# A change to a kernel

A Trainium2 kernel in raw Bass. Each change is traced through the code before it is run; then its result is given, and at the end why.

## The inputs

From the reference program:

~~~python
D_MODEL = 2048
BATCH = 1
SEQ = 256
DEPTH = 1
GDN_HEADS = 8
GDN_HEAD_DIM = 128
GDN_WIDTH = GDN_HEADS * GDN_HEAD_DIM
GDN_CONV = 4
GDN_CHUNK = 64
MOBA_HEADS = 8
MOBA_HEAD_DIM = 128
MOBA_WIDTH = MOBA_HEADS * MOBA_HEAD_DIM
MOBA_BLOCK = 256
MOBA_TOPK = 3
MOBA_Q_CHUNK = 16
REL_BUCKETS = 32
REL_MAX_DIST = 2048
D_FF = ((8 * D_MODEL // 3 + 255) // 256) * 256
PROJ_SPLITS = (GDN_WIDTH,) * 4 + (GDN_HEADS,) * 2 + (MOBA_WIDTH,) * 3 + (D_MODEL,) * 2
D_PROJ = sum(PROJ_SPLITS)
RMS_EPS = 1e-6
NEG_INF = -1e30
DEPTH_2 = 2
N_A = DEPTH_2 // 2
N_B = DEPTH_2 - N_A
A_QK_DIM = 128
A_V_DIM = 2 * A_QK_DIM
A_HEADS = D_MODEL // A_V_DIM
A_WIDTH = A_HEADS * A_V_DIM
B_HEAD_DIM = 128
B_HEADS = D_MODEL // B_HEAD_DIM
B_WIDTH = B_HEADS * B_HEAD_DIM
BLOCK = 128
NEG = -1e30
EPS = 1e-5
DN_ALPHA = (2.0 * DEPTH_2) ** 0.25
DN_BETA = (8.0 * DEPTH_2) ** -0.25
_drawn_inputs = setup_inputs
def setup_inputs(seed=0):
    out = dict(first_inputs(seed))
    for name, value in second_inputs(seed + 1).items():
        if name != "x":
            out[name + "_2"] = value
    return out
def setup_inputs(seed=0):
    import zlib
    import numpy as np
    out = dict(_drawn_inputs(seed))
    spreads = {}
    factors = {'q_norm_w': 4.722,
     'k_norm_w': 4.987,
     'b_mod_2': 5.634,
     'a_lam_q2_2': 2.698,
     'a_lam_k2_2': 8.0,
     'a_subln_g_2': 8.0,
     'kv_b_mod_2': 8.0}
    for name, (base, spread) in spreads.items():
        noise = np.random.default_rng([zlib.crc32(name.encode()), seed]).standard_normal(out[name].shape)
        drawn = base * np.exp(spread * noise) if base else spread * noise
        out[name] = __import__('jax').numpy.asarray(drawn.astype(out[name].dtype))
    for name, factor in factors.items():
        out[name] = (out[name] * factor).astype(out[name].dtype)
    return out
~~~

## The kernel

This version passes the check below. Parts that the changes do not touch are left out, as marked.

~~~python
import math
from contextlib import ExitStack
import numpy as np
import concourse.bass as bass
from concourse import mybir
F32 = mybir.dt.float32
F32R = mybir.dt.float32r
ALU = mybir.AluOpType
ACT = mybir.ActivationFunctionType
AX = mybir.AxisListType
ds = bass.ds
P = 128
T = 256
HALVES = T // P
D = 2048
KD = D // P
H1 = 8
DH = 128
# ... lines 19 to 24 left out
COLS = 512
RING = 4
RMS_EPS = 1e-6
EPS = 1e-5
NEG = -1e30
# ... lines 30 to 33 left out
BUCKETS, MAX_DIST = 32, 2048
IDENT, ONES, CAUSAL, DIST = 0, 128, 256, 384
KEEP_W = 640
FLIP, INCL, LEVELS, RESET, ONEHOT = 0, 128, 256, 1024, 1280
EARLY_W = 1792
LEVEL_SIZES = [1, 2, 4, 8, 16, 32]
MIX_W, FFN_W, CONV_W = 0, 16, 32
QN_W, KN_W, C_VEC, B_MOD = 128, 129, 130, 146
# ... lines 42 to 44 left out
def shape_constants():
# ... lines 46 to 53 left out
    early = np.zeros((P, EARLY_W), np.float32)
# ... lines 55 to 68 left out
class Chain:
    def __init__(self, engine, sem):
        self.engine, self.sem, self.n = engine, sem, 0
    def inc(self, ins):
        ins.then_inc(self.sem, 1)
        self.n = self.n + 1
    def wait(self):
        self.engine.wait_ge(self.sem, self.n)
    def link(self, ins):
        self.inc(ins)
        self.wait()
def block_kernel(nc, x, norm_mix_w, w_in, conv_w, a_log, dt_bias, gdn_o_norm_w, q_norm_w, k_norm_w,
# ... lines 81 to 85 left out
    with ctx:
        at = [16512]
        def place(name, shape, dtype, offset=None):
            nbytes = 4 * int(np.prod(shape[1:]))
            if offset is None:
                offset = at[0]
# ... lines 92 to 100 left out
        small = place("small", [P, 512], F32)
# ... lines 102 to 107 left out
        def slot(name, n, shape, dtype=F32, extra=0):
            return place(name, shape, dtype, region + n * K8 + extra)
        conv_out = slot("conv_out", 0, [P, 3 * H1, T])
# ... lines 111 to 117 left out
        early = slot("early", 14, [P, EARLY_W], extra=0)
# ... lines 119 to 121 left out
        sq = slot("sq", 7, [P, 4, 512])
# ... lines 123 to 132 left out
        gates8 = slot("gates8", 12, [P, 5, T])
        g_rows32 = slot("g_rows32", 12, [P, T], extra=5 * T * 4)
        onorm_bc = slot("onorm_bc", 12, [P, DH], extra=6 * T * 4)
        v_new = half_slot("v_new", 0, [P, HALVES, HG, DH])
# ... lines 137 to 139 left out
        u_gdn = half_slot("u_gdn", 7, [P, HALVES, HG, DH])
        w_t = [slot(f"w_t{g}", 1, [P, HG, T], extra=g * K8 // 2) for g in range(2)]
        inv = [slot(f"inv{g}", 2, [P, HALVES, HG, P], extra=g * K8 // 2) for g in range(2)]
        o_gdn = slot("o_gdn", 13, [P, HALVES, H1, DH])
        z_sb = half_slot("z_sb", 3, [P, HALVES, W1])
        o_sq = slot("o_sq", 7, [P, H1, DH])
# ... lines 146 to 152 stand in the diff
        probs = slot("probs", 11, [P, 4, 3 * P], extra=2048)
        probs_t = slot("probs_t", 12, [P, 2, 3 * P])
        yb_hi = slot("yb_hi", 4, [P, H1, T], F32R)
        yb_lo = slot("yb_lo", 7, [P, H1, T], F32R)
        gates = slot("gates", 0, [P, HALVES, 2 * D])
# ... lines 158 to 160 left out
        hid_lo = slot("hid_lo", 0, [P, KF, T], F32R, extra=KF * T * 4)
# ... lines 162 to 186 left out
        SS, RR, GCOL, BB, EGL, NEGA, ALOG, DTB = 0, 32, 64, 128, 144, 176, 177, 178
        E6, E5, QNS, BFC, MX, SUM, RCP, LAM, RELB, FCOL, CACT = (
            179, 180, 181, 182, 192, 256, 320, 384, 400, 416, 448)
        c_act = small[:, CACT:CACT + KD]
        def sm(col, n=1, p0=0, p1=P):
            return small[p0:p1, col:col + n]
        def over_free(ap, n):
            return ap.unsqueeze(2).broadcast_to([ap.shape[0], ap.shape[1], n])
        def over_heads(ap, n):
            return ap.unsqueeze(1).broadcast_to([ap.shape[0], n, ap.shape[1]])
        ident = keep[:, IDENT:IDENT + P]
        ones = keep[:, ONES:ONES + P]
        bank = [ctx.enter_context(nc.psum_tensor(f"bank{b}", [P, COLS], F32)) for b in range(8)]
        acc = (bank[0:2], bank[2:4])
        TURN, SPARE, MODB = 4, 6, 7
        spill = nc.dram_tensor("spill", (T, 8 * W1), F32).ap()
        gate_scr = nc.dram_tensor("gate_scr", (32, T), F32).ap()
        rel_scr = nc.dram_tensor("rel_scr", (H1, 512), F32).ap()
        f_scr = nc.dram_tensor("f_scr", (H3, T), F32).ap()
        mods = nc.dram_tensor("mods", (MOD_COLS // P, P), F32).ap()
        SPILL_Z, SPILL_QKV, SPILL_GATES = 0, W1, 4 * W1
# ... lines 208 to 226 left out
        def halves(ap2d):
            return ap2d.rearrange("(h p) c -> p h c", p=P)
# ... lines 229 to 233 left out
        turned, turn_hi, turn_free = sem("turned"), sem("turn_hi"), sem("turn_free")
# ... lines 235 to 239 left out
        def signal(name):
            if name not in S:
                S[name] = sem(name)
            return S[name]
# ... lines 244 to 255 left out
        products, unit0, body0, turn0, mod0, cut0 = {}, 0, 0, 0, 0, 0
        for name, bodies, units, turns in PLAN:
# ... lines 258 to 276 left out
        def rest(slots):
            for _ in range(slots):
                yield
# ... lines 280 to 282 left out
        def _(sp):
            loads = signal("vectors_in")
            sp.dma_start(keep[:], keep_const).then_inc(signal("keep_in"), 16)
            sp.dma_start(xs[:], halves(x[0])).then_inc(signal("x_in"), 16)
            for dst, src in vector_rows():
                sp.dma_start(dst, src).then_inc(loads, 16)
            sp.dma_start(early[:], early_const).then_inc(signal("early_in"), 16)
            sp.dma_start(ws_raw[:], w_in[0][:, 4 * W1:4 * W1 + 2 * H1].rearrange("(t p) n -> p t n", p=P)).then_inc(
                signal("ws_in"), 16)
            def load(pr, i, j, w, pair, col):
                if not (isinstance(i, int) and pr.unit0 + i * pr.units + j < RING):
                    sp.wait_ge(lo_done, i * pr.units + (pr.unit0 + j - RING + 1))
                src = w[2 * P * pair:2 * P * (pair + 1), ds(col, COLS)].rearrange("(t p) n -> p t n", p=P)
                sp.dma_start(raw[:, j % RING], src).then_inc(w_landed[j % RING], 16)
# ... lines 297 to 374 left out
        def _(pe):
            def turn(n, src):
                if not isinstance(n, int) or n >= 2:
                    pe.wait_ge(turn_free, n - 1)
# ... lines 379 to 383 left out
            def turn_all(n0, pairs, block_of):
                for q in range(pairs):
                    def src(f, th, q=q):
# ... lines 387 to 389 left out
            def turn_stage(pr, i, x):
                pe.wait_ge(drained[x], i * 2 + 2 * (pr.body0 + 1))
                first = pr.turn0 + (2 * x if pr.turns == 4 else 0)
                for q in range(2):
                    def src(f, th, q=q):
# ... lines 395 to 415 left out
            def mod_reduce(n):
                pe.wait_ge(gemv_step, n * KD + KD)
                pe.matmul(bank[MODB][0:1, :], ones[:, 0:1], gemv_sum[:], start=True, stop=True).then_inc(mod_sum, 1)
# ... lines 419 to 453 left out
            pe.wait_ge(turn_free, 8)
# ... lines 455 to 463 left out
            pr = products["qkv"]
            turned_body("qkv", 0, u_hi, u_lo)
            with pe.Fori(1, pr.bodies) as i:
                turned_body("qkv", i, u_hi, u_lo)
            def four_heads(dst, lhs, rhs, th):
                for h in range(HG):
# ... lines 470 to 495 stand in the diff
                        pe.wait_ge(signal("kv_turn_used"), 4 * hg + g - 1)
                    for h in range(HG):
                        b = conv_out[:, (1 + g // 2) * H1 + HG * hg + h, th * P:(th + 1) * P]
                        ins = pe.transpose(bank[4 + g % 2][:, h * P:(h + 1) * P], b, ident)
                    ins.then_inc(signal("kv_turned"), 1)
                    yield
                yield
                def kq(b, first, th):
                    tok = slice(th * P, (th + 1) * P)
                    for h in range(HG):
                        ins = pe.matmul(bank[b][:, h * P:(h + 1) * P], conv_out[:, H1 + HG * hg + h, tok],
                                        conv_out[:, first + HG * hg + h, tok], start=True, stop=True)
                    return ins
                pe.wait_ge(signal("kv_turn_used"), 4 * hg + 4)
                kq(4, H1, 0)
                kq(5, 0, 0).then_inc(signal("kq"), 1)
# ... lines 512 to 518 stand in the diff
                kq(4, 0, 1).then_inc(signal("kq"), 1)
                yield from rest(3)
                pe.wait_ge(signal("inv_first"), 2 * hg + 2)
                pe.wait_ge(signal("kq_used"), 4 * hg + 4)
                for th in range(HALVES):
                    for h in range(HG):
                        ins = pe.transpose(bank[5 + th][:, h * P:(h + 1) * P], inv_t[:, th, h], ident)
                    ins.then_inc(signal("inv_turned"), 1)
                yield from rest(2)
# ... lines 528 to 562 left out
                for n in range(T // CHUNK):
# ... lines 564 to 583 left out
                    if n == 2:
                        pe.wait_ge(signal("o_copied"), 2 * hg + 1)
# ... lines 586 to 592 left out
                    ins.then_inc(signal("o_sum"), 1)
# ... lines 594 to 596 left out
            for i in range(pr.bodies):
                def due(j, i=i):
                    if i == 0 and j == 3:
                        turn_stage(products["qkv"], products["qkv"].bodies - 1, 1)
                    next(mixer, None)
                plain_body("spill", i, u_hi, u_lo, due)
            for _ in mixer:
                pass
            pe.wait_ge(signal("o_copied"), 4)
            pe.wait_ge(signal("ya_ready"), HALVES)
            pr = products["branch"]
            turn_all(pr.ahead0, H1 // 2, lambda f, th: o_gdn[:, th, f])
# ... lines 609 to 616 stand in the diff
            pe.wait_ge(signal("bias_in"), 16)
            flip = early[:, FLIP:FLIP + P]
            def moba_scores(h):
                if h >= 2:
                    pe.wait_ge(signal("b_exp"), h - 1)
                b = bank[h % 2]
                for o, q, keys, bias in ((b[:, 0:P], 0, P, bias_b[:, h, P:T]), (b[:, P:3 * P], 1, T, bias_b[:, h])):
                    pe.matmul(o, qk_t[:, h, q * P:(q + 1) * P], qk_t[:, H1 + h, 0:keys], start=True, stop=False)
                    ins = pe.matmul(o, flip, bias, start=False, stop=True)
# ... lines 626 to 635 left out
            for h in range(H1):
# ... lines 637 to 644 left out
                pe.matmul(b[:, P:T], qkv_b[:, 1, 2 * H1 + h], pt[:, T:3 * P], start=False, stop=True).then_inc(
# ... lines 646 to 660 left out
            pe.wait_ge(turn_free, pr.turn0 + pr.bodies * pr.turns)
# ... lines 662 to 665 left out
            pe.wait_ge(turn_free, pr.turn0)
# ... lines 667 to 677 left out
            pe.wait_ge(turn_free, pr.turn0 + pr.bodies * pr.turns)
            plain("down", hid_hi, hid_lo)
            def modulated(name, n):
                pr = products[name]
                if n < 2:
                    pe.wait_ge(signal("mod_rows_in"), 16 * (n + 1))
                    r0, r1 = ((0, 48), (48, 128))[n]
                    pe.transpose(bank[SPARE][:, 0:r1 - r0], mod_rows[0:r1 - r0, :], ident[0:r1 - r0, 0:r1 - r0]).then_inc(
# ... lines 686 to 692 left out
                pe.wait_ge(turn_free, pr.turn0)
# ... lines 694 to 721 left out
            def gate_product(name, p, queries, width, parts):
                pr = products[name]
                for i in range(pr.bodies):
                    def due(j, i=i):
# ... lines 726 to 731 left out
                        for h in heads_at(p, slot, 4):
                            if h == 0:
                                pe.wait_ge(turn_free, pr.ahead0)
# ... lines 735 to 739 left out
            def second_out(name, block_of, n):
# ... lines 741 to 744 left out
                pe.wait_ge(turn_free, pr.turn0)
                plain(name, s_hi, s_lo)
            modulated("v2", 0)
            pe.matmul(bank[SPARE][:, 128:130], ones, small[:, LAM:LAM + 2], start=True, stop=True).then_inc(
# ... lines 749 to 781 left out
        def _(act):
            own = Chain(act, act_own)
            def split(pr, i, j):
                n0 = pr.unit0 + RING + j
                s = j % RING
                act.wait_ge(w_landed[s], i * (4 * pr.units) + 16 * (n0 // RING + 1))
                act.wait_ge(w_used, i * pr.units + (n0 - RING + 1))
# ... lines 789 to 829 left out
            def root(n, src, dst, scale, eps_col, what):
                act.activation(dst, src, ACT.Sqrt, bias=sm(eps_col, 1), scale=scale).then_inc(signal(what), 1)
# ... lines 832 to 834 left out
            own.wait()
# ... lines 836 to 847 left out
            def silu_conv(i, q):
                pr = products["qkv"]
                act.wait_ge(turn_free, i * 4 + (pr.turn0 + q + 1))
                blk = conv_out[:, ds(i * H1 + 2 * q, 2)]
                act.activation(blk, blk, ACT.Silu).then_inc(signal("silu_done"), 1)
# ... lines 853 to 867 left out
            def spill_drain(pr, i, x):
# ... lines 869 to 872 left out
                func = ACT.Silu if first < SPILL_QKV else ACT.Copy if first < SPILL_GATES else ACT.Sigmoid
# ... lines 874 to 876 left out
                act.dma_start(halves(spill[:, first:first + COLS]), stage[:, x]).then_inc(out_sem, 16)
            hd = slice(32, 32 + H1)
            four = "p (h c) -> p h c"
            def delta_net():
                act.wait_ge(signal("logits"), 1)
# ... lines 882 to 924 stand in the diff
                rows_of = slice(HG * hg, HG * hg + HG)
                act.dma_start(g_rows[:], bc_rows(gate_scr[H1:2 * H1][rows_of], HG)).then_inc(signal("g_in"), 16)
                act.dma_start(beta_rows[:], bc_rows(gate_scr[0:H1][rows_of], HG)).then_inc(signal("beta_in"), 16)
            def delta_group(hg):
                act.wait_ge(signal("g_in"), 16 * (hg + 1))
                if hg:
                    act.wait_ge(signal("q_decayed"), hg)
                    act.wait_ge(signal("o_sum"), 4 * hg)
                act.activation(exp_g[:], g_rows[:], ACT.Exp)
                act.activation(small[:, EGL + 16 * hg:EGL + 16 * hg + 16].rearrange("p (h n) -> p h n", h=HG),
                               g_rows[:, :, CHUNK - 1:T:CHUNK], ACT.Exp).then_inc(signal("exp_g"), 1)
                yield
                for th in range(HALVES):
                    act.wait_ge(signal("decay_arg"), 2 * hg + th + 1)
                    act.activation(decay[:, th], decay[:, th], ACT.Exp).then_inc(signal("decay_exp"), 1)
# ... lines 940 to 960 left out
                else:
                    act.wait_ge(signal("u_sum"), 4)
                    act.wait_ge(signal("spilledA"), 16)
                    act.wait_ge(signal("spilledB"), 16)
                    act.dma_start(z_sb[:], halves(spill[:, SPILL_Z:SPILL_Z + W1])).then_inc(signal("z_in"), 16)
                    act.dma_start(onorm_bc[:], bc_vector(gdn_o_norm_w[0])).then_inc(signal("onorm_in"), 16)
                yield from rest(6)
                for th in range(HALVES):
                    act.wait_ge(signal("o_sum"), 4 * hg + 2 * th + 2)
                    act.copy(o_gdn[:, th, HG * hg:HG * hg + HG], bank[6][:].rearrange(four, h=HG)).then_inc(
                        signal("o_copied"), 1)
                    yield from rest(6 if th == 0 else 1)
            pr = products["spill"]
            mixer = delta_net()
            for i in range(pr.bodies):
                def between(j, i=i):
                    if i == 0:
                        silu_before(j, products["qkv"].bodies - 1)
                    next(mixer, None)
                body("spill", i, spill_drain, between)
            for _ in mixer:
                pass
# ... lines 983 to 1007 stand in the diff
                act.activation(qk_t[:, 2 * q:2 * q + 2], bank[TURN + (n0 + q) % 2][:].rearrange("p (f t) -> p f t", f=2),
                               ACT.Copy, scale=sm(QNS) if q < H1 // 2 else cols[:, KN_W:KN_W + 1]).then_inc(turn_free, 1)
            def exps(p, a, src, dst):
                act.wait_ge(signal(p + "_max"), a + 1)
                c = 2 * a
                act.activation(dst[:, 0:P], src[:, 0:P], ACT.Exp, bias=sm(MX + c), accum_out=sm(SUM + c))
                act.activation(dst[:, P:3 * P], src[:, P:3 * P], ACT.Exp, bias=sm(MX + c + 1),
                               accum_out=sm(SUM + c + 1)).then_inc(signal(p + "_exp"), 1)
# ... lines 1016 to 1020 left out
            def yb_high(h):
                act.wait_ge(signal("b_out"), h + 1)
                act.copy(yb_hi[:, h], bank[TURN + h % 2][:, 0:T]).then_inc(signal("yb_high"), 1)
            for h in range(H1):
                exps("b", h, bank[h % 2], probs[:, h % 4])
                if h >= 1:
                    copy_turned("b", h - 1, probs_t)
                if h >= 2:
                    yb_high(h - 2)
            copy_turned("b", H1 - 1, probs_t)
            yb_high(H1 - 2)
            yb_high(H1 - 1)
            act.wait_ge(signal("yb_done"), H1)
            act.dma_start(gates[:], halves(spill[:, SPILL_GATES:8 * W1])).then_inc(signal("gates_in"), 16)
            def mixed_high(j, i):
                if j == 2:
                    his_of_stage(products["branch"], i, 0, mix_hi)
            body("branch", 0, nothing)
            with act.Fori(1, pr.bodies) as i:
                body("branch", i, nothing, lambda j: mixed_high(j, i - 1))
            mixed_high(2, pr.bodies - 1)
            with act.Fori(0, products["w_out"].bodies) as i:
# ... lines 1043 to 1046 left out
            for th in range(HALVES):
                own.inc(act.activation(xn2[:, th], xs[:, th], ACT.Square, accum_out=sm(SS + th)))
            own.wait()
# ... lines 1050 to 1075 left out
            def out_of_turn(pr, i, q, dst, scale):
                act.wait_ge(turned, i * 4 + (pr.turn0 + q + 1))
                act.activation(dst[:, ds(i * 8 + 2 * q, 2)], bank[TURN + q % 2][:].rearrange("p (f t) -> p f t", f=2),
                               ACT.Copy, scale=scale).then_inc(turn_free, 1)
# ... lines 1080 to 1126 left out
            def gate_product(name, p, queries, width, parts):
                pr = products[name]
                for i in range(pr.bodies):
                    def between(j, i=i):
# ... lines 1131 to 1139 left out
                        for h in heads_at(p, slot, 7):
# ... lines 1141 to 1146 left out
                            if p == "d":
                                own.wait()
# ... lines 1149 to 1152 left out
            act.activation(sm(LAM, 2), bank[SPARE][:, 128:130], ACT.Exp).then_inc(signal("lam_exp"), 1)
# ... lines 1154 to 1170 left out
            act.activation(zf_sb[0:H3, 0], zf_sb[0:H3, 0], ACT.Ln, bias=1.0).then_inc(signal("forget_log"), 1)
# ... lines 1172 to 1183 left out
        def _(dve):
# ... lines 1185 to 1202 left out
            def lo_of_turn(n, parity, dst, hi, scale_col=None):
# ... lines 1204 to 1213 left out
                ins.then_inc(turn_free, 1)
            def los_of_stage(pr, i, x, dst, hi):
                for q in range(2):
                    at_ = ds(i * 4 + 2 * q, 2)
                    lo_of_turn(i * pr.turns + (pr.cut0 + q), q, dst[:, at_], hi[:, at_])
            def normed_rows(n, dst, src):
                dve.wait_ge(signal("root_x"), n)
                own.link(dve.reciprocal(sm(RR, HALVES), sm(RR, HALVES)))
                for th in range(HALVES):
                    dve.tensor_scalar(dst[:, th], src[:, th], sm(RR + th), None, ALU.mult).then_inc(signal("xn_ready"), 1)
# ... lines 1224 to 1248 left out
            def conv_pair(pr, i, q):
# ... lines 1250 to 1252 left out
                for tap in range(TAPS - 1, -1, -1):
                    s = TAPS - 1 - tap
                    for f in range(2):
                        src = b[:, f * T:(f + 1) * T]
# ... lines 1257 to 1265 left out
                ins.then_inc(turn_free, 1)
# ... lines 1267 to 1284 left out
            hd = slice(32, 32 + H1)
            four = "p (h c) -> p h c"
            def delta_net():
                logits = bank[SPARE][hd, 0:T]
                dve.wait_ge(signal("logits"), 1)
                dve.tensor_scalar(gates8[hd, 0], logits, sm(DTB, 1, 32, 40), 0.0, ALU.add, ALU.min).then_inc(
                    signal("logits_read"), 1)
                dve.tensor_scalar(gates8[hd, 1], logits, sm(DTB, 1, 32, 40), 0.0, ALU.add, ALU.max).then_inc(
                    signal("logits_read"), 1)
                dve.wait_ge(signal("logits_read"), 2)
                dve.tensor_tensor(gates8[hd, 0], gates8[hd, 0], gates8[hd, 1], ALU.subtract).then_inc(signal("softplus_arg"), 1)
                yield from rest(2)
                dve.wait_ge(signal("softplus_log"), 1)
                own.link(dve.tensor_tensor(gates8[hd, 1], gates8[hd, 1], gates8[hd, 0], ALU.add))
                own.link(dve.tensor_scalar(gates8[hd, 1], gates8[hd, 1], sm(NEGA, 1, 32, 40), -1.0, ALU.mult, ALU.mult))
                dve.wait_ge(signal("early_in"), 16)
                own.link(dve.tensor_tensor_scan(gates8[hd, 2], early[hd, RESET:RESET + T], gates8[hd, 1], 0.0, ALU.mult, ALU.add))
                by_chunk = gates8[hd, 2].rearrange("h (n c) -> h n c", c=CHUNK)
# ... lines 1303 to 1339 stand in the diff
            def delta_group(hg):
                own.wait()
                dve.wait_ge(signal("g_in"), 16 * (hg + 1))
                if hg:
                    dve.wait_ge(signal("o_sum"), 4 * hg)
                for th in range(HALVES):
                    own.link(dve.tensor_tensor(decay[:, th], g_rows[:, :, th * P:(th + 1) * P],
                                               over_free(per_token(th, 1, hg), P), ALU.subtract))
# ... lines 1348 to 1366 left out
                for th in range(HALVES):
                    yield
                    own.wait()
# ... lines 1370 to 1382 left out
                for th in range(HALVES):
                    own.link(level(0, th))
                    dve.tensor_tensor(inv_t[:, th], over_heads(ident, HG), l_level[:, th], ALU.subtract).then_inc(
# ... lines 1386 to 1432 left out
                for n in range(1, T // CHUNK):
# ... lines 1434 to 1439 left out
                    if n < T // CHUNK - 1:
                        end = small[:, EGL + 16 * hg:EGL + 16 * hg + 16].rearrange("p (h n) -> p h n", h=HG)[:, :, n:n + 1]
                        if n >= 2:
                            dve.wait_ge(signal("o_sum"), 4 * hg + n)
# ... lines 1444 to 1446 left out
                        dve.tensor_tensor(state[:, new], state[:, new], bank[5][:].rearrange(four, h=HG), ALU.add).then_inc(
# ... lines 1448 to 1454 left out
            for i in range(products["spill"].bodies):
                def between(j, i=i):
                    if i == 0:
                        conv_before(j, products["qkv"].bodies - 1)
                    next(mixer, None)
                body("spill", i, nothing, between)
            for _ in mixer:
                pass
# ... lines 1463 to 1480 stand in the diff
                own.link(dve.tensor_reduce(sm(c + 1), src[:, P:3 * P], AX.X, ALU.max))
                dve.tensor_scalar(sm(c, 2), sm(c, 2), -1.0, None, ALU.mult).then_inc(signal(p + "_max"), 1)
            def over_sums(p, a, dst):
                c = 2 * a
                dve.wait_ge(signal(p + "_exp"), a + 1)
                own.link(dve.reciprocal(sm(RCP + c, 2), sm(SUM + c, 2)))
                dve.tensor_scalar(dst[:, 0:P], dst[:, 0:P], sm(RCP + c), None, ALU.mult)
                return dve.tensor_scalar(dst[:, P:3 * P], dst[:, P:3 * P], sm(RCP + c + 1), None, ALU.mult)
            def yb_low(h):
                dve.wait_ge(signal("yb_high"), h + 1)
                dve.tensor_tensor(yb_lo[:, h], bank[TURN + h % 2][:, 0:T], yb_hi[:, h].bitcast(F32), ALU.subtract).then_inc(
# ... lines 1492 to 1503 left out
            def branch_drain(pr, i, x):
# ... lines 1505 to 1507 left out
                if x == 1:
                    dve.wait_ge(drained[1], i * 2 + 2 * (pr.body0 + 1))
                    for th in range(HALVES):
                        dve.tensor_tensor(stage[:, 0, th], stage[:, 0, th], stage[:, 1, th], ALU.add).then_inc(
# ... lines 1512 to 1515 left out
            body("branch", 0, branch_drain)
            with dve.Fori(1, pr.bodies) as i:
                body("branch", i, branch_drain, lambda j: mixed_low(j, i - 1))
            mixed_low(2, pr.bodies - 1)
            def add_to_x(pr, i, x):
                for th in range(HALVES):
                    c = xs[:, th, ds(i * (2 * COLS) + x * COLS, COLS)]
                    dve.tensor_tensor(c, c, acc[x][th][:], ALU.add).then_inc(drained[x], 1)
# ... lines 1524 to 1543 left out
            def modulated(name, n):
                pr = products[name]
                if n < 2:
                    r0, r1 = ((0, 48), (48, 128))[n]
                    dve.wait_ge(signal("modc_sum"), n + 1)
                    bias = B_MOD + r0
# ... lines 1550 to 1559 left out
                for q in range(8):
                    dve.wait_ge(turned, pr.ahead0 + q + 1)
# ... lines 1562 to 1570 left out
                    dve.tensor_tensor(s_lo[:, 2 * q:2 * q + 2], stage[:, x, 0].rearrange("p (f t) -> p f t", f=2),
                                      s_hi[:, 2 * q:2 * q + 2].bitcast(F32), ALU.subtract).then_inc(turn_free, 1)
# ... lines 1573 to 1577 left out
            def residual_drain(pr, i, x):
                for th in range(HALVES):
                    at_ = ds(i * (2 * COLS) + x * COLS, COLS)
                    dve.tensor_tensor(stage[:, x, th], acc[x][th][:], gate_bc[:, at_], ALU.mult).then_inc(drained[x], 1)
                dve.wait_ge(drained[x], i * 2 + 2 * (pr.body0 + 1))
                for th in range(HALVES):
                    c = xs[:, th, ds(i * (2 * COLS) + x * COLS, COLS)]
                    dve.scalar_tensor_tensor(out=c, in0=c, scalar=ALPHA, in1=stage[:, x, th], op0=ALU.mult,
                                             op1=ALU.add).then_inc(signal("x_mixed"), 1)
            def layer_tail(name, layer, last):
# ... lines 1588 to 1603 left out
                for th in range(HALVES):
# ... lines 1605 to 1608 left out
                    dve.tensor_tensor(xs[:, th], xs[:, th], lnb_bc[:], ALU.add).then_inc(signal("ln_out"), 1)
            dist = keep[:, DIST:DIST + T]
            def alibi(a):
# ... lines 1612 to 1617 left out
                dve.scalar_tensor_tensor(out=s[:, P:3 * P], in0=dist, scalar=slope, in1=b[:, P:3 * P], op0=ALU.mult,
                                         op1=ALU.add).then_inc(signal("d_biased"), 1)
# ... lines 1620 to 1639 left out
            def decayed(h):
# ... lines 1641 to 1646 left out
                dve.scalar_tensor_tensor(out=s[:, P:3 * P], in0=b[:, P:3 * P], scalar=sm(FCOL + H3 + h), in1=f_rows[:, h],
                                         op0=ALU.add, op1=ALU.subtract).then_inc(signal("f_biased"), 1)
                dve.wait_ge(signal("f_biased"), h + 1)
                maxima("f", h, s)
            def gate_outputs(pr, c, width):
                n = pr.body0 + c // 2
                dve.wait_ge(drained[c % 2], 2 * (n + 1))
                own.wait()
# ... lines 1655 to 1713 left out
            dve.tensor_tensor_scan(zf_sb[0:H3, 0], keep[0:H3, ONES:ONES + 1].broadcast_to([H3, T]), zf_sb[0:H3, 1], 0.0,
                                   ALU.mult, ALU.add).then_inc(signal("f_ready"), 1)
# ... lines 1716 to 1727 left out
def kernel(**inputs):
# ... lines 1729 to 1731 left out
    keep, early = shape_constants()
# ... lines 1733 to 1742 left out
~~~

## The check

Each version is built for the chip and then run in the instruction-level simulator with its race detector on. The run must end, and the outputs must be finite and agree with the reference within bounds. A version can fail by a data race, a semaphore race, a deadlock, NaN or inf, wrong values, a read of memory that it has not written, or a refusal by the build. The simulator fills memory that was never written with NaN and refuses most reads of bytes that still belong to an earlier tile.

## Change 1, to the kernel above

~~~diff
--- before.py
+++ after.py
@@ -146,7 +146,7 @@
         ya_hi = slot("ya_hi", 5, [P, H1, T], F32R)
         ya_lo = slot("ya_lo", 6, [P, H1, T], F32R)
         qkv_b = slot("qkv_b", 0, [P, HALVES, 3 * H1, DH])
-        sq_b = slot("sq_b", 7, [P, 2 * H1, DH])
+        sq_b = slot("sq_b", 11, [P, 2 * H1, DH], extra=2048)
         qk_t = slot("qk_t", 8, [P, 2 * H1, T])
         bias_b = slot("bias_b", 10, [P, H1, T])
         rel_rows = slot("rel_rows", 11, [P, 512])
@@ -470,26 +470,31 @@
                     ins = pe.matmul(dst[:, h * P:(h + 1) * P], lhs[:, th, h], rhs[:, th, h], start=True, stop=True)
                 return ins
             def delta_net():
-                yield from rest(8)
-                pe.wait_ge(turn_free, products["branch"].ahead0)
+                yield from rest(2)
+                pe.wait_ge(signal("logits_read"), 2)
+                pe.wait_ge(signal("softplus_log"), 1)
                 for r in range(8):
                     pe.wait_ge(signal("sq_done"), r + 1)
-                    if r >= 2:
-                        pe.wait_ge(signal("root_done"), r - 1)
-                    pe.matmul(bank[4 + r % 2][:], ones, sq[:, r % 4], start=True, stop=True).then_inc(signal("sq_sum"), 1)
+                    if r:
+                        pe.wait_ge(signal("root_done"), r)
+                    pe.matmul(bank[SPARE][:], ones, sq[:, r % 4], start=True, stop=True).then_inc(signal("sq_sum"), 1)
                     if r == 5:
                         pe.wait_ge(signal("rows32_in"), 16)
-                        pe.wait_ge(signal("logits_read"), 2)
+                        pe.wait_ge(turn_free, products["branch"].ahead0)
                         for th in range(HALVES):
-                            ins = pe.transpose(bank[SPARE][:, th * 32:(th + 1) * 32], g_rows32[0:32, th * P:(th + 1) * P],
+                            ins = pe.transpose(bank[TURN][:, th * 32:(th + 1) * 32], g_rows32[0:32, th * P:(th + 1) * P],
                                                ident[0:32, 0:32])
                         ins.then_inc(signal("gcols_sum"), 1)
-                    yield
-                yield from rest(2)
+                    yield from rest(2)
+                pe.wait_ge(signal("gcols_ready"), 1)
                 for hg in range(2):
                     yield from delta_group(hg)
+                yield
+                pe.wait_ge(signal("o_copied"), 4)
+                pe.matmul(bank[SPARE][0:H1, 0:T], small[0:BUCKETS, RELB:RELB + H1], early[0:BUCKETS, ONEHOT:ONEHOT + T],
+                          start=True, stop=True).then_inc(signal("rel_sum"), 1)
             def delta_group(hg):
-                pe.wait_ge(signal("normed"), 8)
+                pe.wait_ge(signal("normed"), 8 if hg else 6)
                 for g in range(4):
                     th = g % 2
                     if g >= 2:
@@ -512,7 +517,7 @@
                 yield
                 if hg:
                     pe.wait_ge(signal("o_copied"), 2 * hg)
-                pe.wait_ge(signal("gcols_ready"), 1)
+                pe.wait_ge(signal("root_done"), 8)
                 kq(6, H1, 1)
                 yield
                 pe.wait_ge(signal("kq_used"), 4 * hg + 1)
@@ -609,8 +614,6 @@
             pe.wait_ge(signal("o_copied"), 4)
             pe.wait_ge(drained[0], 2 * pr.body0)
             pe.wait_ge(drained[1], 2 * pr.body0)
-            pe.matmul(bank[SPARE][0:H1, 0:T], small[0:BUCKETS, RELB:RELB + H1], early[0:BUCKETS, ONEHOT:ONEHOT + T],
-                      start=True, stop=True).then_inc(signal("rel_sum"), 1)
             pe.wait_ge(signal("qkb_normed"), HALVES)
             turn_all(pr.ahead0 + H1 // 2, H1, lambda f, th: qkv_b[:, th, f])
             pe.wait_ge(turn_free, pr.turn0)
@@ -882,43 +885,65 @@
                 own.inc(act.activation(gates8[0:H1, 0], bank[SPARE][0:H1, 0:T], ACT.Sigmoid))
                 own.link(act.activation(sm(NEGA, 1, 32, 40), sm(ALOG, 1, 32, 40), ACT.Exp))
                 yield
-                act.wait_ge(signal("softplus_arg"), 1)
-                own.link(act.activation(gates8[hd, 0], gates8[hd, 0], ACT.Exp))
-                act.activation(gates8[hd, 0], gates8[hd, 0], ACT.Ln, bias=1.0).then_inc(signal("softplus_log"), 1)
-                yield from rest(2)
-                act.wait_ge(signal("g_summed"), 1)
-                own.inc(act.activation(gates8[hd, 3], gates8[hd, 3], ACT.Exp))
-                own.link(act.activation(gates8[hd, 4], gates8[hd, 2], ACT.Exp))
-                for n, src in enumerate((gates8[0:H1, 0], gates8[hd, 2], gates8[hd, 3], gates8[hd, 4])):
-                    act.dma_start(gate_scr[n * H1:(n + 1) * H1, :], src).then_inc(signal("gates_out"), 16)
-                yield from rest(3)
-                act.wait_ge(signal("gates_out"), 64)
-                act.dma_start(g_rows32[0:32, :], gate_scr).then_inc(signal("rows32_in"), 16)
-                yield
-                act.wait_ge(signal("silu_done"), 4 * products["qkv"].bodies)
-                for r in range(10):
-                    if r < 8:
-                        if r >= 4:
-                            act.wait_ge(signal("normed"), r - 3)
-                        act.activation(sq[:, r % 4], conv_out[:, 2 * r:2 * r + 2].rearrange("p b t -> p (b t)"),
-                                       ACT.Square).then_inc(signal("sq_done"), 1)
-                    if r >= 2:
-                        act.wait_ge(signal("sq_sum"), r - 1)
-                        root(r, bank[4 + r % 2][:], sq[:, (r - 2) % 4], 1.0, E6, "root_done")
-                    if r == 9:
+                for at_ in range(1, 18):
+                    if at_ == 1:
+                        act.wait_ge(signal("softplus_arg"), 1)
+                        own.link(act.activation(gates8[hd, 0], gates8[hd, 0], ACT.Exp))
+                        act.activation(gates8[hd, 0], gates8[hd, 0], ACT.Ln, bias=1.0).then_inc(signal("softplus_log"), 1)
+                    if at_ == 4:
+                        act.wait_ge(signal("g_summed"), 1)
+                        own.inc(act.activation(gates8[hd, 3], gates8[hd, 3], ACT.Exp))
+                        own.link(act.activation(gates8[hd, 4], gates8[hd, 2], ACT.Exp))
+                        for n, src in enumerate((gates8[0:H1, 0], gates8[hd, 2], gates8[hd, 3], gates8[hd, 4])):
+                            act.dma_start(gate_scr[n * H1:(n + 1) * H1, :], src).then_inc(signal("gates_out"), 16)
+                    if at_ == 8:
+                        act.wait_ge(signal("gates_out"), 64)
+                        act.dma_start(g_rows32[0:32, :], gate_scr).then_inc(signal("rows32_in"), 16)
                         rows_in(0)
+                    if at_ % 2:
+                        r = at_ // 2
+                        if r >= 1:
+                            act.wait_ge(signal("sq_sum"), r)
+                            root(r, bank[SPARE][:], sq[:, (r - 1) % 4], 1.0, E6, "root_done")
+                        if r < 8:
+                            act.wait_ge(signal("silu_done"), r + 1)
+                            if r >= 4:
+                                act.wait_ge(signal("normed"), r - 3)
+                            act.activation(sq[:, r % 4], conv_out[:, 2 * r:2 * r + 2].rearrange("p b t -> p (b t)"),
+                                           ACT.Square).then_inc(signal("sq_done"), 1)
                     yield
-                yield
                 for hg in range(2):
                     yield from delta_group(hg)
+                act.wait_ge(signal("o_sum"), 8)
+                act.wait_ge(signal("spilledA"), 64)
+                act.wait_ge(signal("spilledB"), 64)
+                act.dma_start(qkv_b[:].rearrange("p h b c -> p h (b c)"), halves(spill[:, SPILL_QKV:SPILL_GATES])).then_inc(
+                    signal("qkvb_in"), 16)
+                act.wait_ge(signal("o_copied"), 4)
+                act.activation(o_sq[:], o_gdn[:, 0], ACT.Square).then_inc(signal("o_sq"), 1)
+                yield from rest(2)
+                act.wait_ge(signal("o_ss"), 1)
+                root(0, sm(SS, H1), sm(RR, H1), 1.0 / DH, E6, "root_o")
+                act.activation(o_sq[:], o_gdn[:, 1], ACT.Square).then_inc(signal("o_sq"), 1)
+                yield
+                act.wait_ge(signal("rel_ready"), 2)
+                act.dma_start(rel_scr, rel_rows[0:H1, :]).then_inc(signal("rel_out"), 16)
+                yield from rest(2)
+                act.wait_ge(signal("rel_out"), 16)
+                act.dma_start(bias_b[:], bass.AP(rel_scr.tensor, rel_scr.offset, [[1, P], [512, H1], [1, T]])).then_inc(
+                    signal("bias_in"), 16)
+                yield
+                act.wait_ge(signal("o_ss"), 2)
+                root(0, sm(SS + H1, H1), sm(RR + H1, H1), 1.0 / DH, E6, "root_o")
+                yield
+                act.wait_ge(signal("qkvb_in"), 16)
                 for th in range(HALVES):
                     if th:
-                        act.wait_ge(signal("o_ss"), th)
-                    act.wait_ge(signal("o_copied"), 4)
-                    act.activation(o_sq[:], o_gdn[:, th], ACT.Square).then_inc(signal("o_sq"), 1)
-                    yield from rest(4 if th else 2)
-                    act.wait_ge(signal("o_ss"), th + 1)
-                    root(0, sm(SS + th * H1, H1), sm(RR + th * H1, H1), 1.0 / DH, E6, "root_o")
+                        act.wait_ge(signal("qkb_ss"), th)
+                    act.activation(sq_b[:], qkv_b[:, th, 0:2 * H1], ACT.Square).then_inc(signal("qkb_sq"), 1)
+                    yield from rest(2)
+                act.wait_ge(signal("qkb_ss"), HALVES)
+                root(0, sm(MX, 4 * H1), sm(SUM, 4 * H1), 1.0 / DH, E6, "root_qkb")
             def rows_in(hg):
                 if hg:
                     act.wait_ge(signal("u_sum"), 2 * hg)
@@ -983,25 +1008,6 @@
             pr = products["branch"]
             for q in range(H1 // 2):
                 hi_of_turn(pr.ahead0 + q, (pr.ahead0 + q) % 2, ya_hi[:, 2 * q:2 * q + 2])
-            act.wait_ge(signal("ya_ready"), HALVES)
-            act.wait_ge(signal("o_sum"), 8)
-            act.wait_ge(signal("spilledA"), 16 * products["spill"].bodies)
-            act.wait_ge(signal("spilledB"), 16 * products["spill"].bodies)
-            act.dma_start(qkv_b[:].rearrange("p h b c -> p h (b c)"), halves(spill[:, SPILL_QKV:SPILL_GATES])).then_inc(
-                signal("qkvb_in"), 16)
-            act.wait_ge(signal("rel_ready"), 2)
-            act.dma_start(rel_scr, rel_rows[0:H1, :]).then_inc(signal("rel_out"), 16)
-            act.wait_ge(signal("rel_out"), 16)
-            act.dma_start(bias_b[:], bass.AP(rel_scr.tensor, rel_scr.offset, [[1, P], [512, H1], [1, T]])).then_inc(
-                signal("bias_in"), 16)
-            act.wait_ge(signal("qkvb_in"), 16)
-            for th in range(HALVES):
-                if th:
-                    act.wait_ge(signal("qkb_ss"), th)
-                act.activation(sq_b[:].rearrange("p b c -> p (b c)"), qkv_b[:, th, 0:2 * H1].rearrange(
-                    "p b c -> p (b c)"), ACT.Square).then_inc(signal("qkb_sq"), 1)
-            act.wait_ge(signal("qkb_ss"), HALVES)
-            root(0, sm(SS, 4 * H1), sm(RR, 4 * H1), 1.0 / DH, E6, "root_qkb")
             n0 = pr.ahead0 + H1 // 2
             for q in range(H1):
                 act.wait_ge(turned, n0 + q + 1)
@@ -1303,37 +1309,71 @@
                 dve.tensor_tensor(gates8[hd, 3].rearrange("h (n c) -> h n c", c=CHUNK),
                                   by_chunk[:, :, CHUNK - 1:CHUNK].broadcast_to([H1, T // CHUNK, CHUNK]), by_chunk,
                                   ALU.subtract).then_inc(signal("g_summed"), 1)
-                yield from rest(8)
+                yield
                 for r in range(8):
                     dve.wait_ge(signal("root_done"), r + 1)
                     own.link(dve.reciprocal(sq[:, r % 4], sq[:, r % 4]))
                     blk = conv_out[:, 2 * r:2 * r + 2].rearrange("p b t -> p (b t)")
                     dve.scalar_tensor_tensor(out=blk, in0=blk, scalar=SCALE if r < 4 else 1.0, in1=sq[:, r % 4],
                                              op0=ALU.mult, op1=ALU.mult).then_inc(signal("normed"), 1)
-                    if r == 4:
+                    if r == 5:
                         dve.wait_ge(signal("gcols_sum"), 1)
-                        dve.tensor_copy(small[:, GCOL:GCOL + 64], bank[SPARE][:, 0:64]).then_inc(signal("gcols_ready"), 1)
+                        dve.tensor_copy(small[:, GCOL:GCOL + 64], bank[TURN][:, 0:64]).then_inc(signal("gcols_ready"), 1)
                         dve.wait_ge(signal("gcols_ready"), 1)
                         for th in range(HALVES):
                             own.inc(dve.tensor_tensor(sm(BB + th * H1, H1), per_token(th, 0), per_token(th, 3), ALU.mult))
-                    yield
+                    yield from rest(2 if r < 7 else 1)
                 for hg in range(2):
                     yield from delta_group(hg)
-                yield
+                dve.memset(rel_rows[0:H1, T:2 * T], NEG).then_inc(signal("rel_ready"), 1)
                 dve.wait_ge(signal("onorm_in"), 16)
                 dve.wait_ge(signal("z_in"), 16)
-                for th in range(HALVES):
+                def squares(th):
                     dve.wait_ge(signal("o_sq"), th + 1)
                     dve.tensor_reduce(sm(SS + th * H1, H1), o_sq[:], AX.X, ALU.add).then_inc(signal("o_ss"), 1)
-                    yield from rest(2)
+                def over_root(th):
                     dve.wait_ge(signal("root_o"), th + 1)
                     own.link(dve.reciprocal(sm(RR + th * H1, H1), sm(RR + th * H1, H1)))
-                    own.link(dve.tensor_tensor(o_gdn[:, th], o_gdn[:, th], over_free(sm(RR + th * H1, H1), DH), ALU.mult))
-                    yield
-                    own.link(dve.tensor_tensor(o_gdn[:, th], o_gdn[:, th], over_heads(onorm_bc[:], H1), ALU.mult))
-                    yield
+                    own.inc(dve.tensor_tensor(o_gdn[:, th], o_gdn[:, th], over_free(sm(RR + th * H1, H1), DH), ALU.mult))
+                def weighted(th):
+                    own.wait()
+                    own.inc(dve.tensor_tensor(o_gdn[:, th], o_gdn[:, th], over_heads(onorm_bc[:], H1), ALU.mult))
+                def gated(th):
+                    own.wait()
                     dve.tensor_tensor(o_gdn[:, th], o_gdn[:, th], z_sb[:, th].rearrange("p (h c) -> p h c", c=DH),
                                       ALU.mult).then_inc(signal("ya_ready"), 1)
+                def squares_b(th):
+                    dve.wait_ge(signal("qkb_sq"), th + 1)
+                    dve.tensor_reduce(sm(MX + th * 2 * H1, 2 * H1), sq_b[:], AX.X, ALU.add).then_inc(signal("qkb_ss"), 1)
+                yield
+                squares(0)
+                yield
+                dve.wait_ge(signal("rel_sum"), 1)
+                dve.tensor_copy(rel_rows[0:H1, 0:T], bank[SPARE][0:H1, 0:T]).then_inc(signal("rel_ready"), 1)
+                yield
+                squares(1)
+                over_root(0)
+                yield
+                weighted(0)
+                yield
+                gated(0)
+                yield from rest(2)
+                over_root(1)
+                yield
+                weighted(1)
+                squares_b(0)
+                yield
+                gated(1)
+                yield
+                squares_b(1)
+                yield from rest(2)
+                dve.wait_ge(signal("root_qkb"), 1)
+                own.link(dve.reciprocal(sm(SUM, 4 * H1), sm(SUM, 4 * H1)))
+                for th in range(HALVES):
+                    b = qkv_b[:, th, 0:2 * H1]
+                    dve.tensor_tensor(b, b, over_free(sm(SUM + th * 2 * H1, 2 * H1), DH), ALU.mult).then_inc(
+                        signal("qkb_normed"), 1)
+                    yield
             def per_token(th, what, hg=None):
                 n = GCOL + 32 * th + H1 * what
                 return small[:, n:n + H1] if hg is None else small[:, n + HG * hg:n + HG * hg + HG]
@@ -1463,18 +1503,6 @@
             pr = products["branch"]
             for q in range(H1 // 2):
                 lo_of_turn(pr.cut_ahead0 + q, (pr.ahead0 + q) % 2, ya_lo[:, 2 * q:2 * q + 2], ya_hi[:, 2 * q:2 * q + 2])
-            dve.memset(rel_rows[0:H1, T:2 * T], NEG).then_inc(signal("rel_ready"), 1)
-            dve.wait_ge(signal("rel_sum"), 1)
-            dve.tensor_copy(rel_rows[0:H1, 0:T], bank[SPARE][0:H1, 0:T]).then_inc(signal("rel_ready"), 1)
-            for th in range(HALVES):
-                dve.wait_ge(signal("qkb_sq"), th + 1)
-                dve.tensor_reduce(sm(SS + th * 2 * H1, 2 * H1), sq_b[:], AX.X, ALU.add).then_inc(signal("qkb_ss"), 1)
-            dve.wait_ge(signal("root_qkb"), 1)
-            own.link(dve.reciprocal(sm(RR, 4 * H1), sm(RR, 4 * H1)))
-            for th in range(HALVES):
-                b = qkv_b[:, th, 0:2 * H1]
-                dve.tensor_tensor(b, b, over_free(sm(RR + th * 2 * H1, 2 * H1), DH), ALU.mult).then_inc(
-                    signal("qkb_normed"), 1)
             def maxima(p, a, src):
                 c = MX + 2 * a
                 own.inc(dve.tensor_reduce(sm(c), src[:, 0:P], AX.X, ALU.max))
~~~

### Trace

1. Hunks, in order.
   - `sq_b` moves from slot 7 to slot 11 plus 2048 bytes.
   - PE `delta_net`: the sums of squares go to `bank[SPARE]` (6) instead of banks 4/5, and the gate-column transposes go to `bank[TURN]` (4). Yields become two per round. `gcols_ready` moves, `normed` becomes 6 for `hg` 0, and the `rel_sum` matmul joins the mixer.
   - PE `delta_group`: the wait before `kq(6, H1, 1)` is now `root_done` 8.
   - PE branch: the old `rel_sum` matmul goes.
   - ACT `delta_net`: one loop over `at_`, with `rows_in(0)` at 8. The `qkv_b` load, the bias loads and the `sq_b` squares join the mixer, and the statistics use `MX`/`SUM`.
   - ACT branch: the old block goes, with waits on `ya_ready`, `o_sum`, `spilledA`, `spilledB`, `rel_ready`, `rel_out`, `qkvb_in` and `qkb_ss`.
   - DVE `delta_net`: new cadence, `gcols` from bank 4, norm helpers, `squares_b`, and `qkv_b` scaled there.
   - DVE branch: the matching block goes.

2. `sq_b` space. It has 16 x 128 x 4 = 8192 bytes, from slot 11 + 2048 to slot 12 + 2048 (a slot is 8 KiB). `rel_rows` is 512 x 4 = 2048 bytes and ends where `sq_b` starts. In slot 12 it covers `gates8[:, 0]` and `[:, 1]`. Row 0 is last read by the DMA to `gate_scr`, closed by `act.wait_ge(signal("gates_out"), 64)`. Row 1 is last read by the DVE scan before `g_summed`. `onorm_bc` starts at byte 6144, clear of it. `probs` and `probs_t` come after `qkb_normed`. Other tenants of slot 11 are on omitted lines.

3. Mixer cadence: does the earlier start deadlock? Taking first calls as j = 0, PE round r runs at j = 2 + 2r, ACT square r at j = 1 + 2r, ACT root r at j = 3 + 2r, and DVE round r at j = 3 + 2r.
   - r = 0: PE at 2 needs `softplus_log` 1 and `sq_done` 1, both from ACT at 1. ACT at 3 needs `sq_sum` 1.
   - r = 4: PE at 10 needs `root_done` 4, from ACT at 9. The ACT square at 9 needs `normed` 1, from DVE at 3.
   - r = 7: PE at 16 needs `root_done` 7, from ACT at 15. DVE finishes at 17.
   All three preludes still total 18 yields: PE 2 + 16, ACT 1 + 17, DVE 2 + 1 + 14 + 1. No cycle appears on the printed lines; the positions of `conv_before` and `silu_before` are omitted.

4. Bank 6 between users. The logits are read by two DVE instructions and by the ACT sigmoid. PE waits for `logits_read` 2 and `softplus_log` 1, and the latter follows the sigmoid through `own.link`. Each next sum waits for `root_done` r, so no matmul meets a read. `kq(6, ...)` waits for `root_done` 8. The relative-bias matmul waits for `o_copied` 4. These accesses are ordered.

5. Bank 4. PE waits `turn_free` at `branch.ahead0` before the transposes, so all earlier turned blocks have been read. `pe.wait_ge(signal("gcols_ready"), 1)` precedes the group's transposes into bank 4. Closed.

6. `normed` 6 for `hg` 0. Rounds 4 and 5 cover blocks 8 to 11, the four keys used; rounds 0 and 1 cover queries 0 to 3. Values (blocks 16 up) need their Silu. The `silu_done` 12 wait is gone, but the passing version met that wait at about ACT call 8, so those ACT instructions are issued by then. Root 5, which leads to `normed` 6, is issued at j = 13, and ScalarE is strict FIFO. Closed.

7. Statistics. `sm(MX, 32)` is columns 192 to 223 and `sm(SUM, 32)` is 256 to 287; neither meets `BFC`, `RCP` or `RELB`. DVE reads `SUM` only after `root_qkb`. The later `maxima` and `exps` follow `qkb_normed` through PE. Closed.

8. `qkv_b` load. It overwrites slots 0 to 2 (`w_t`, `inv`, `conv_out`). ACT waits for `o_sum` 8, after the last listed PE output sum. On the DRAM side, `SPILL_QKV:SPILL_GATES` is columns 1024 to 4095. One body drains 2 x 512 columns, so body 0 is z and bodies 1 to 3 are qkv. Four DMAs on each semaphore give 64, so `spilledA` 64 and `spilledB` 64 are the right thresholds for this load, provided stage reuse waits for each earlier DMA; that part of `spill_drain` is omitted.

9. The removed waits. The old block held `act.wait_ge(signal("spilledA"), 16 * products["spill"].bodies)` and the same for B. The width is 8 x 1024 = 8192 columns, so there are 8 bodies and the old threshold was 128. Who else needs 128? ACT later issues `act.dma_start(gates[:], halves(spill[:, SPILL_GATES:8 * W1]))`, which reads columns 4096 to 8191, written by the spill DMAs of bodies 4 to 7.

10. Tracing what orders that read after body 7's writes. Body 7 issues `act.dma_start(halves(spill[:, first:first + COLS]), stage[:, x]).then_inc(out_sem, 16)` for columns 7168 to 7679 and 7680 to 8191. A stage-reuse wait before these could cover bodies 4 to 6 only, since no later spill body reuses the buffers. After the mixer, ACT runs `hi_of_turn`, the `qk_t` turns, the `exps` and `yb_high`. Its wait before the gates load is `yb_done` H1, a chain through attention from `qkb_normed` and `bias_in`, and that chain starts at 64. No printed wait now reaches 128 on either semaphore.

11. Could the shared ACT queue order them? On the Trainium skill's DMA page, two DMAs through the same engine are not ordered: a later one can read before an earlier write lands, and only the full completion semaphore proves landing. The long attention phase makes stale data unlikely in time, but it is not an ordering edge, and the race detector looks for one. `stage` may have a gap too: body 7's DMA reads it, and `branch_drain` then writes it after a chain that formerly included 128. Any wait in that function's first lines is omitted.

12. Remaining places. `rel_rows` is memset by DVE right after the groups, possibly before PE's final sums; whether its bytes have a PE reader depends on omitted placements. `o_sq` waits for `o_copied` 4, and its reuse for th = 1 waits for `o_ss` 1. `sq_b` reuse waits for `qkb_ss` 1. `bias_b` is loaded after `rel_out` 16. These are ordered.

13. Weighing. Bank traffic, cadence and statistics close. The finding is the unreplaced full-spill wait: the gates read of DRAM `spill` has no printed edge from the last body's writes. Timing would probably give finite, right values, so the expected first failure is a reported data race on `spill`, or on `stage`. An omitted wait for 128 would remove it, which leaves some chance of a pass.

Verdict before the run: it fails with a data race (chance of passing: 27 in 100).

### Result

The version failed with a semaphore race.

~~~text
SemaphoreRace: Activation (I-13888) increments semaphore 111:turn_free from 24 to 25 and is not ordered after PE (I-6638)'s wait for it >= 24, which can be met by DVE (I-17519) (incremented it to 24) and also by this update: on hardware the wait may pass after either.
~~~

## Trying a fix

PE's wait for turn_free >= 24 is `turn(25, ...)`, which waits for n - 1. Here ahead0 is 20, so the `ya` turns 20 to 23 are freed by DVE, up to 24, and ACT frees turn 24 from 24 to 25. ACT needs only PE's turn 24, which waited for 23, so its increment follows neither PE's later wait nor DVE's increment to 24. Formerly `qkb_normed` was incremented after DVE's four `lo_of_turn` calls. Moving it into DVE `delta_net` removed that order. PE must see 24 before the first `qk_t` turn, which keeps the normalization early. The move also dropped the full `spilledA` and `spilledB` waits, 128 each, before the `gates` load. That load needs them back, and likely the reuse of `stage` does too.

~~~diff
--- before.py
+++ after.py
@@ -616,4 +616,5 @@
             pe.wait_ge(drained[1], 2 * pr.body0)
             pe.wait_ge(signal("qkb_normed"), HALVES)
+            pe.wait_ge(turn_free, pr.ahead0 + H1 // 2)
             turn_all(pr.ahead0 + H1 // 2, H1, lambda f, th: qkv_b[:, th, f])
             pe.wait_ge(turn_free, pr.turn0)
@@ -1038,4 +1039,6 @@
             yb_high(H1 - 1)
             act.wait_ge(signal("yb_done"), H1)
+            act.wait_ge(signal("spilledA"), 16 * products["spill"].bodies)
+            act.wait_ge(signal("spilledB"), 16 * products["spill"].bodies)
             act.dma_start(gates[:], halves(spill[:, SPILL_GATES:8 * W1])).then_inc(signal("gates_in"), 16)
             def mixed_high(j, i):
~~~

ACT's increment to 25 now follows PE's turn 24, which follows a wait for all 24 earlier increments. DVE can supply the last of them without any `qk_t` turn, so no cycle arises. The spill waits use the old thresholds of 128, already attainable, and order the `gates` read. What remains is a hidden fault on left-out lines, such as another tenant of slot 11 or a reuse of `stage` before `gates_in`. A pass is more likely than not. Chance of passing: 77 in 100.

The patched version passed the check.

The run confirms that the patched version passes in the simulator; it was not run on a chip. The wait for `pr.ahead0 + H1 // 2` cures the fault. It gives up the overlap of turn 24 with DVE's last `ya_lo` read, and a wait on ACT before its first `qk_t` copy would also serve. No run tested the two spill waits alone, and what the try says of `stage` rests on left-out lines.

## Why change 1 failed

The rule comes from the message: an increment must not be able to meet an earlier wait meant for another engine's increment. It is safe when ordered after that wait, or after the increments that the wait counts. Before the change `pe.wait_ge(signal("qkb_normed"), HALVES)` gave that order, because DVE's program put the scaling last.

A chip could be harmed: turn 25 reuses the bank of turn 23 while DVE may still read it for `ya_lo`. The Trainium skill's PSUM page says such overlap raises an error and returns wrong data.

The trace in hindsight. No step visited the `turn_free` handover after the mixer. Step 5 closed `turn_free` only at `branch.ahead0`, and step 10 passed over "the `qk_t` turns" as links in a chain. It was left unchecked that `qkb_normed`, still awaited at the same PE line, meant the same thing after its DVE producer moved ahead of `lo_of_turn`. The printed code showed it: `ins.then_inc(turn_free, 1)` on DVE, `.then_inc(turn_free, 1)` on ACT, the guard `n - 1`, and the removed DVE block that had followed the `ya_lo` loop. Step 13's claim that bank traffic closes was therefore false: banks 6 and 4 had been checked around the mixer, not the bank that turns 23 and 25 share.

Steps 9 to 11 found a different gap, the lost `spilledA` and `spilledB` waits at 128. The message does not report it, and no run shown isolates it. On the printed lines the finding stands, and the patched version does not have the gap in that read, since it restores both waits before the `gates` load. Step 13's forecast of a data race on `spill` or `stage` as the first failure was wrong.

To carry over. When a block that signals another engine is moved earlier, check what its old position also ordered. In particular, where two engines increment one counting semaphore in turn, check each wait that counts the first engine's increments: an increment by the second that the wait does not count must be ordered after that wait, or after the increments that it counts.
